# A change to a kernel

A Trainium2 kernel in Tile for eight cores. Each change is traced through the code before it is run; then its result is given, and at the end why.

## The inputs

From the reference program:

~~~python
D_MODEL = 1024
BATCH = 1
SEQ = 256
DEPTH = 1
POOL_WINDOWS = (2, 4, 8, 16)
POOL_GROUPS = 4
POOL_GROUP_DIM = 128
POOL_WIDTH = POOL_GROUPS * POOL_GROUP_DIM
SB_HEADS = 8
SB_HEAD_DIM = 64
SB_WIDTH = SB_HEADS * SB_HEAD_DIM
Q_BLOCK = 128
IN_COLS = POOL_WIDTH + 3 * SB_WIDTH + 2 * D_MODEL
N_EXPERTS = 32
TOP_K = 4
D_EXPERT = D_MODEL
SWIGLU_LIMIT = 7.0
SWIGLU_ALPHA = 1.702
EXPERT_BLOCK = 256
EPS = 1e-6
kernel_name = "hybrid_pool_stickbreaking_moe_block"
_drawn_inputs = setup_float32
def setup_float32(seed: int = 0) -> dict:
    key = jax.random.key(0)
    ks = jax.random.split(key, 20)
    f32 = jnp.float32
    nrm = lambda k, shape, fan_in: jax.random.normal(k, shape, f32) * (fan_in ** -0.5)
    L = DEPTH
    return {
        "x": jax.random.normal(ks[0], (BATCH, SEQ, D_MODEL), f32),
        "norm1_g": 1.0 + 0.05 * jax.random.normal(ks[1], (L, D_MODEL), f32),
        "w_in": nrm(ks[2], (L, D_MODEL, IN_COLS), D_MODEL),
        "q_norm_g": 1.0 + 0.05 * jax.random.normal(ks[3], (L, SB_HEAD_DIM), f32),
        "k_norm_g": 1.0 + 0.05 * jax.random.normal(ks[4], (L, SB_HEAD_DIM), f32),
        "w_pool_grp": nrm(ks[5], (L, POOL_GROUPS, POOL_GROUP_DIM, POOL_GROUP_DIM), POOL_GROUP_DIM),
        "pool_scale": 1.0 + 0.1 * jax.random.normal(ks[6], (L, POOL_WIDTH), f32),
        "w_pool_up": nrm(ks[7], (L, POOL_WIDTH, D_MODEL), POOL_WIDTH),
        "w_attn_up": nrm(ks[8], (L, SB_WIDTH, D_MODEL), SB_WIDTH),
        "w_out": nrm(ks[9], (L, D_MODEL, D_MODEL), D_MODEL),
        "norm2_g": 1.0 + 0.05 * jax.random.normal(ks[10], (L, D_MODEL), f32),
        "w_router": nrm(ks[11], (L, D_MODEL, N_EXPERTS), D_MODEL),
        "b_router": 0.01 * jax.random.normal(ks[12], (L, N_EXPERTS), f32),
        "w_gate_up": nrm(ks[13], (L, N_EXPERTS, D_MODEL, 2 * D_EXPERT), D_MODEL),
        "b_gate_up": 0.01 * jax.random.normal(ks[14], (L, N_EXPERTS, 2 * D_EXPERT), f32),
        "w_down": nrm(ks[15], (L, N_EXPERTS, D_EXPERT, D_MODEL), D_EXPERT),
        "b_down": 0.01 * jax.random.normal(ks[16], (L, N_EXPERTS, D_MODEL), f32),
    }
def setup_float32(seed=0):
    import zlib
    import numpy as np
    out = dict(_drawn_inputs(seed))
    spreads = {}
    factors = {'b_router': 3.474, 'b_gate_up': 8.0, 'b_down': 8.0, 'q_norm_g': 3.04}
    for name, (base, spread) in spreads.items():
        noise = np.random.default_rng([zlib.crc32(name.encode()), seed]).standard_normal(out[name].shape)
        drawn = base * np.exp(spread * noise) if base else spread * noise
        out[name] = __import__('jax').numpy.asarray(drawn.astype(out[name].dtype))
    for name, factor in factors.items():
        out[name] = (out[name] * factor).astype(out[name].dtype)
    return out
def setup_inputs():
    return {k: jnp.asarray(v).astype(jnp.bfloat16) for k, v in setup_float32(0).items()}
~~~

## The kernel

This version passes the check below. Parts that the changes do not touch are left out, as marked.

~~~python
import numpy as np
import concourse.bass as bass
from concourse import mybir
BF = mybir.dt.bfloat16
F16 = mybir.dt.float16
F32 = mybir.dt.float32
ALU = mybir.AluOpType
ACT = mybir.ActivationFunctionType
AX = mybir.AxisListType
GROUPS = [list(range(8))]
EPS = 1e-6
CAP = 64
DEPTH = 3
RING = 28
def input_shard_spec():
    ax = ("core_a", "core_b", "hbm")
    return {
        "w_pool_up": (None, None, ax),
        "w_attn_up": (None, None, ax),
        "w_out": (None, None, ax),
        "w_router": (None, ax, None),
        "w_gate_up": (None, ax, None, None),
        "b_gate_up": (None, ax, None),
        "w_down": (None, ax, None, None),
        "b_down": (None, ax, None),
    }
def kernel(tc, ins, outs):
    nc = tc.nc
    out = outs[0]
    SYNC = mybir.DependencyInfo(mybir.DependencyClass.Sync, mybir.DependencyReason.DATA)
    NOSYNC = mybir.DependencyInfo(mybir.DependencyClass.NoSync, mybir.DependencyReason.DATA)
# ... lines 32 to 35 left out
    core_tab = nc.inline_tensor(core_np, name="core_tab")
    with (
        tc.sbuf_pool(name="const", bufs=1) as cp,
        tc.sbuf_pool(name="ring", bufs=RING) as rp,
        tc.sbuf_pool(name="keep", bufs=1) as sp,
        tc.psum_pool(name="pm", bufs=8) as pm,
    ):
        t_cm = tc.sbuf_pool(name="early", bufs=1)
        tp = t_cm.__enter__()
        def ps(name, shape=(128, 512), dt=F32):
            return pm.tile(list(shape), dt, name=name, tag="m")
        nc.scalar.preload_act_table_set("natural_log_exp_and_others")
        pid = nc.sync.partition_id()
        vpid = nc.vector.partition_id()
        apid = nc.scalar.partition_id()
        x_sb = tp.tile([128, 2, 1024], BF, name="x_sb")
        for j in range(2):
            nc.sync.dma_start(out=x_sb[:, j, :], in_=ins["x"][0, j * 128:(j + 1) * 128, :])
        w_in = ins["w_in"]
        w_p = tp.tile([128, 8, 4, 64], BF, name="w_p")
        w_g = tp.tile([128, 8, 2, 128], BF, name="w_g")
        for m in range(4):
            nc.sync.dma_start(out=w_p[:, :, m, :], in_=w_in[0, :, bass.ds(pid * 64 + m * 512, 64)].rearrange("(k p) f -> p k f", p=128))
        for m in range(2):
            nc.sync.dma_start(out=w_g[:, :, m, :], in_=w_in[0, :, bass.ds(pid * 128 + 2048 + m * 1024, 128)].rearrange("(k p) f -> p k f", p=128))
        wgrp = tp.tile([128, 4, 128], BF, name="wgrp")
        nc.sync.dma_start(out=wgrp[:], in_=ins["w_pool_grp"][0].rearrange("g c d -> (g c) d").rearrange("(p k) d -> p k d", k=4))
        wpu = tp.tile([128, 4, 128], BF, name="wpu")
        nc.sync.dma_start(out=wpu[:], in_=ins["w_pool_up"][0].rearrange("(k p) f -> p k f", p=128))
        wau = tp.tile([128, 4, 128], BF, name="wau")
        nc.sync.dma_start(out=wau[:], in_=ins["w_attn_up"][0].rearrange("(p k) f -> p k f", k=4))
        wout = tp.tile([128, 8, 128], BF, name="wout")
        nc.sync.dma_start(out=wout[:], in_=ins["w_out"][0].rearrange("(p k) f -> p k f", k=8))
        va = sp.tile([128, 128], BF, name="va")
        vb = sp.tile([128, 128], BF, name="vb")
        nc.vector.memset(va[:], 0.0)
        nc.vector.memset(vb[:], 0.0)
        core_c = cp.tile([128, 2], F32, name="core_c")
        nc.scalar.dma_start(out=core_c[:], in_=core_tab[bass.ds(apid, 1), :, :].rearrange("a p c -> (a p) c"))
        nc.scalar.dma_start(out=va[0:8, :], in_=ins["norm1_g"][0].rearrange("(k p) -> k p", p=128))
        nc.scalar.dma_start(out=va[8:9, 0:64], in_=ins["q_norm_g"][:, :])
        nc.scalar.dma_start(out=va[9:10, 0:64], in_=ins["k_norm_g"][:, :])
        issued = []
        def piece(src, shape, name, depth=DEPTH):
            t = rp.tile(shape, BF, name=name, tag="w")
            ins_ = nc.sync.dma_start(out=t[:], in_=src)
            if len(issued) >= depth:
                tc.add_manual_dep(ins_.ins, issued[-depth].ins.name, SYNC, reason="depth")
            issued.append(ins_)
            return t
        wgu = {}
        for e in range(4):
            for k in range(8):
                wgu[e, k] = piece(ins["w_gate_up"][0, e, k * 128:(k + 1) * 128, :], [128, 2048], f"wgu{e}_{k}")
        wdn = {}
        down_order = [(c, e) for c in (0, 1) for e in range(4)] + [(2, 0), (2, 1), (3, 0), (3, 1), (2, 2), (2, 3), (3, 2), (3, 3)]
        ahead = 0
        for c, e in down_order:
            src = ins["w_down"][0, e, :, c * 256:(c + 1) * 256].rearrange("(k p) f -> p k f", p=128)
            cuts = {(2, 3): (0, 4, 8), (3, 2): (0, 4, 8), (3, 3): (0, 4, 6, 8)}.get((c, e), (0, 8))
            for k0, k1 in zip(cuts, cuts[1:]):
                if (c, e) == (2, 3) or (c == 3 and e > 1):
                    ahead += 1
                t = piece(src[:, k0:k1, :], [128, k1 - k0, 256], f"wdn{c}_{e}_{k0}", depth=DEPTH + ahead)
                for k in range(k0, k1):
                    wdn[c, e, k] = t[:, k - k0, :]
        ones = cp.tile([128, 128], F32, name="ones")
        nc.vector.memset(ones[:], 1.0)
        ident = cp.tile([128, 128], F32, name="ident")
        nc.gpsimd.affine_select(out=ident[:], in_=ones[:], pattern=[[1, 128]], compare_op=ALU.is_equal, fill=0.0, base=0, channel_multiplier=-1)
        id16 = cp.tile([128, 128], F16, name="id16")
        nc.vector.tensor_copy(id16[:], ident[:])
        idbf = cp.tile([128, 128], BF, name="idbf")
        nc.vector.tensor_copy(idbf[:], ident[:])
        epsc = cp.tile([128, 1], F32, name="epsc")
        nc.vector.memset(epsc[:], EPS)
        on16 = cp.tile([128, 128], F16, name="on16")
        nc.vector.memset(on16[:], 1.0)
        onbf = cp.tile([1, 128], BF, name="onbf")
        nc.vector.memset(onbf[:], 1.0)
        tr16 = cp.tile([128, 128], F16, name="tr16")
        nc.gpsimd.affine_select(out=tr16[:], in_=on16[:], pattern=[[1, 128]], compare_op=ALU.is_gt, fill=0.0, base=0, channel_multiplier=-1)
        ts16 = cp.tile([128, 128], F16, name="ts16")
        nc.gpsimd.affine_select(out=ts16[:], in_=on16[:], pattern=[[-1, 128]], compare_op=ALU.is_gt, fill=0.0, base=0, channel_multiplier=1)
        zbf = cp.tile([128, 128], BF, name="zbf")
        nc.vector.memset(zbf[:], 0.0)
        ngm = cp.tile([128, 128], BF, name="ngm")
        nc.gpsimd.affine_select(out=ngm[:], in_=zbf[:], pattern=[[1, 128]], compare_op=ALU.is_gt, fill=-1e30, base=0, channel_multiplier=-1)
        iotc = cp.tile([128, CAP], F32, name="iotc")
        nc.gpsimd.iota(iotc[:], pattern=[[1, CAP]], base=-4096, channel_multiplier=0, allow_small_or_imprecise_dtypes=True)
        iot4 = cp.tile([128, 4, CAP], F32, name="iot4")
        nc.gpsimd.iota(iot4[:, 0:3, :], pattern=[[0, 3], [1, CAP]], base=-4096, channel_multiplier=0, allow_small_or_imprecise_dtypes=True)
        nc.gpsimd.iota(iot4[:, 3, :].rearrange("p (b a m) -> p b a m", b=2, m=2), pattern=[[2, 2], [4, 16], [1, 2]], base=-4096, channel_multiplier=0, allow_small_or_imprecise_dtypes=True)
        diff = tp.tile([128, 2, 256], F32, name="diff")
        nc.gpsimd.iota(diff[:], pattern=[[-128, 2], [1, 256]], base=0, channel_multiplier=-1, allow_small_or_imprecise_dtypes=True)
        cnt = tp.tile([128, 256], F32, name="cnt")
        nc.gpsimd.iota(cnt[:], pattern=[[1, 256]], base=1, channel_multiplier=0, allow_small_or_imprecise_dtypes=True)
        mw = tp.tile([128, 2, 256], F32, name="mw")
        mw16 = tp.tile([128, 2, 256], F16, name="mw16")
# ... lines 135 to 144 left out
        wr = tp.tile([128, 32], BF, name="wr")
        nc.gpsimd.dma_start(out=wr[:], in_=ins["w_router"][0])
        br = sp.tile([1, 32], BF, name="br")
        nc.gpsimd.dma_start(out=br[:], in_=ins["b_router"][:, :])
        bdn = sp.tile([4, 1024], BF, name="bdn")
# ... lines 150 to 152 left out
        vta = cp.tile([128, 16], F32, name="vta")
        nc.vector.tensor_copy(vta[:], ps_va[:, 0:16])
        self32 = cp.tile([128, 16], F32, name="self32")
        nc.vector.tensor_reduce(out=self32[:], in_=ident[:].rearrange("p (r a) -> p a r", a=16), axis=AX.X, op=ALU.add)
        selr = cp.tile([128, 16], BF, name="selr")
        nc.vector.tensor_copy(selr[:], self32[:])
        iop = cp.tile([128, 1], F32, name="iop")
        nc.gpsimd.iota(iop[:], pattern=[[0, 1]], base=0, channel_multiplier=1, allow_small_or_imprecise_dtypes=True)
        own = cp.tile([128, 1], F32, name="own")
# ... lines 162 to 165 left out
        ss = tp.tile([128, 2], F32, name="ss")
        rs1 = tp.tile([128, 2], F32, name="rs1")
        hn = tp.tile([128, 2, 1024], F16, name="hn")
# ... lines 169 to 174 left out
        hT = tp.tile([128, 8, 256], F16, name="hT")
        for h in range(2):
# ... lines 177 to 181 left out
            for k4 in range(4):
                k = h * 4 + k4
                if k4 % 2:
                    nc.scalar.activation(hT[:, k, :], pt[:, k4, :], ACT.Copy, scale=vta[:, k:k + 1])
                else:
                    nc.vector.tensor_scalar(hT[:, k, :], pt[:, k4, :], vta[:, k:k + 1], None, op0=ALU.mult)
        def allgather(dst, src, pat, stream="ag", **sizes):
            with tc.collective(replica_groups=GROUPS, shared_outs=[dst], sems=1, stream=stream) as cc:
                (recv,) = cc.sems
                inc = cc.remote_dma_broadcast_einops(dst, src, remote_sem=recv, repeat=pat, sizes=sizes or None)
                cc.wait_inc(recv, inc, acquire=[dst])
                return cc.last_trigger
        last = []
        def pe(mm):
            if last:
                tc.add_manual_dep(mm.ins, last[0].ins.name, NOSYNC, reason="order")
            last[:] = [mm]
        ps_p4 = ps("ps_p4", [128, 2, 4, 64])
        for j in range(2):
            for k in range(8):
                nc.tensor.matmul(ps_p4[:, j, :, :], hT[:, k, j * 128:(j + 1) * 128], w_p[:, k, :, :], start=(k == 0), stop=(k == 7))
        qsq = tp.tile([128, 2, 2, 64], F32, name="qsq")
        nc.scalar.activation(qsq[:], ps_p4[:, :, 1:3, :], ACT.Square)
        uv = tp.tile([128, 2, 2, 64], F16, name="uv")
        nc.vector.tensor_copy(uv[:], ps_p4[:, :, 0::3, :])
        qr = tp.tile([128, 2, 2], F32, name="qr")
        nc.vector.tensor_reduce(out=qr[:], in_=qsq[:], axis=AX.X, op=ALU.add)
        nc.scalar.activation(qr[:], qr[:], ACT.Ln, bias=epsc[:], scale=1.0 / 64)
        nc.scalar.activation(qr[:], qr[:], ACT.Exp, scale=-0.5)
        qn = tp.tile([128, 2, 2, 64], F16, name="qn")
        nc.vector.tensor_tensor(qn[:], ps_p4[:, :, 1:3, :], qr[:].unsqueeze(3).broadcast_to([128, 2, 2, 64]), op=ALU.mult)
        ps_d = ps("ps_d", [64, 256])
        nc.tensor.matmul(ps_d[:, 0:128], uv[:, 0, 0, :], mw16[:, 0, 0:128], start=True, stop=True)
        nc.tensor.matmul(ps_d[:, 128:256], uv[:, 0, 0, :], mw16[:, 0, 128:256], start=True, stop=False)
        nc.tensor.matmul(ps_d[:, 128:256], uv[:, 1, 0, :], mw16[:, 1, 128:256], start=False, stop=True)
        dT = tp.tile([64, 256], F16, name="dT")
        nc.scalar.activation(dT[:], ps_d[:], ACT.Copy, scale=-1.0)
        dA = tp.tile([128, 4, 256], F16, name="dA")
        allgather(dA[:], dT[:], "R (a k) f -> S (R a) k f", k=4)
        sg = tp.tile([128, 2, 256], F32, name="sg")
        ps_g = ps("ps_g", [128, 2, 256])
        def gate(s):
            for k in range(8):
                pe(nc.tensor.matmul(ps_g[:, s, :], w_g[:, k, s, :], hT[:, k, :], start=(k == 0), stop=(k == 7)))
        ps_vb = ps("ps_vb", [128, 128], BF)
        nc.tensor.transpose(ps_vb[:], vb[:], idbf[:])
        vt = cp.tile([128, 96], F32, name="vt")
        nc.vector.tensor_copy(vt[:], ps_vb[:, 0:96])
        g2own = cp.tile([128, 1], F32, name="g2own")
        nc.vector.tensor_copy(g2own[:], vt[:, bass.ds(vpid, 1)])
        ps_t = ps("ps_t", [64, 2, 256], F16)
        for m in range(2):
            for j in range(2):
                pe(nc.tensor.transpose(ps_t[:, m, j * 128:(j + 1) * 128], qn[:, j, m, :], id16[:]))
        qk = tp.tile([64, 2, 256], F16, name="qk")
        nc.scalar.activation(qk[:, 0, :], ps_t[:, 0, :], ACT.Copy, scale=vta[0:64, 8:9])
        nc.vector.tensor_scalar(qk[:, 1, :], ps_t[:, 1, :], vta[0:64, 9:10], None, op0=ALU.mult)
        ps_z = ps("ps_z", [128, 384])
        pe(nc.tensor.matmul(ps_z[:, 0:128], qk[:, 1, 0:128], qk[:, 0, 0:128], start=True, stop=False))
        pe(nc.tensor.matmul(ps_z[:, 0:128], idbf[:], ngm[:], start=False, stop=True))
        pe(nc.tensor.matmul(ps_z[:, 128:256], qk[:, 1, 0:128], qk[:, 0, 128:256], start=True, stop=True))
        pe(nc.tensor.matmul(ps_z[:, 256:384], qk[:, 1, 128:256], qk[:, 0, 128:256], start=True, stop=False))
        pe(nc.tensor.matmul(ps_z[:, 256:384], idbf[:], ngm[:], start=False, stop=True))
        mixT = tp.tile([128, 4, 256], F16, name="mixT")
        ps_m = [ps(f"ps_m{g}", [128, 256]) for g in range(4)]
        for k in range(4):
            for g in range(4):
                pe(nc.tensor.matmul(ps_m[g][:], wgrp[32 * g:32 * g + 32, k, :], dA[32 * g:32 * g + 32, k, :], start=(k == 0), stop=(k == 3)))
        gate(0)
        za = tp.tile([128, 384], F32, name="za")
        nc.scalar.activation(za[:], ps_z[:], ACT.Abs, scale=0.125)
        nc.scalar.activation(za[:], za[:], ACT.Exp, scale=-1.0)
        nc.scalar.activation(za[:], za[:], ACT.Ln, bias=1.0)
        zp = tp.tile([128, 384], F32, name="zp")
        nc.vector.tensor_scalar(zp[:], ps_z[:], 0.125, 0.0, op0=ALU.mult, op1=ALU.max)
        lb = tp.tile([128, 384], F32, name="lb")
        nc.vector.tensor_scalar(lb[:], ps_z[:], 0.125, 0.0, op0=ALU.mult, op1=ALU.min)
        l1 = tp.tile([128, 384], F16, name="l1")
        nc.vector.scalar_tensor_tensor(l1[:], zp[:], 60000.0, za[:], op0=ALU.min, op1=ALU.add)
        nc.vector.tensor_tensor(lb[:], lb[:], za[:], op=ALU.subtract)
        ps_r = ps("ps_r", [128, 384])
        pe(nc.tensor.matmul(ps_r[:, 0:128], ts16[:], l1[:, 0:128], start=True, stop=True))
        pe(nc.tensor.matmul(ps_r[:, 256:384], ts16[:], l1[:, 256:384], start=True, stop=True))
        pe(nc.tensor.matmul(ps_r[:, 128:256], ts16[:], l1[:, 128:256], start=True, stop=False))
        pe(nc.tensor.matmul(ps_r[:, 128:256], on16[:], l1[:, 256:384], start=False, stop=True))
        le = nc.vector.tensor_tensor(lb[:], lb[:], ps_r[:], op=ALU.subtract)
        aT = tp.tile([128, 384], F16, name="aT")
        ae = nc.scalar.activation(aT[:], lb[:], ACT.Exp)
        ps_a = ps("ps_a", [64, 256])
        pe(nc.tensor.matmul(ps_a[:, 0:128], uv[:, 0, 1, :], aT[:, 0:128], start=True, stop=True))
        pe(nc.tensor.matmul(ps_a[:, 128:256], uv[:, 0, 1, :], aT[:, 128:256], start=True, stop=False))
        pe(nc.tensor.matmul(ps_a[:, 128:256], uv[:, 1, 1, :], aT[:, 256:384], start=False, stop=True))
        at = tp.tile([64, 256], F16, name="at")
        ac = nc.scalar.copy(at[:], ps_a[:])
        gate(1)
        atA = tp.tile([128, 4, 256], F16, name="atA")
        allgather(atA[:], at[:], "R (a k) f -> S (R a) k f", k=4)
        for g in range(4):
            mx = nc.vector.tensor_scalar(mixT[:, g, :], ps_m[g][:], vt[:, 8 + g:9 + g], None, op0=ALU.mult)
            tc.add_manual_dep(mx.ins, le.ins.name, NOSYNC, reason="order")
        for s in range(2):
            mi = nc.vector.tensor_scalar(sg[:, s, :], ps_g[:, s, :], -1.0, 80.0, op0=ALU.mult, op1=ALU.min)
            tc.add_manual_dep(mi.ins, le.ins.name, NOSYNC, reason="order")
            si = nc.scalar.activation(sg[:, s, :], sg[:, s, :], ACT.Exp)
            tc.add_manual_dep(si.ins, ac.ins.name, NOSYNC, reason="order")
            nc.scalar.activation(sg[:, s, :], sg[:, s, :], ACT.Ln, bias=1.0)
            nc.scalar.activation(sg[:, s, :], sg[:, s, :], ACT.Exp, scale=-1.0)
        ps_po = ps("ps_po", [128, 256])
        for g in range(4):
            pe(nc.tensor.matmul(ps_po[:], wpu[:, g, :], mixT[:, g, :], start=(g == 0), stop=(g == 3)))
        t1 = tp.tile([128, 256], F32, name="t1")
        nc.vector.tensor_tensor(t1[:], sg[:, 0, :], ps_po[:], op=ALU.mult)
        ps_ao = ps("ps_ao", [128, 256])
        for k in range(4):
            pe(nc.tensor.matmul(ps_ao[:], wau[:, k, :], atA[:, k, :], start=(k == 0), stop=(k == 3)))
        t2 = tp.tile([128, 256], F32, name="t2")
        nc.vector.tensor_tensor(t2[:], sg[:, 1, :], ps_ao[:], op=ALU.mult)
        mg = tp.tile([128, 256], F16, name="mg")
        nc.vector.tensor_tensor(mg[:], t1[:], t2[:], op=ALU.add)
        mgA = tp.tile([128, 8, 256], F16, name="mgA")
        allgather(mgA[:], mg[:], "R (a k) f -> S (R a) k f", k=8)
        xc = tp.tile([128, 2, 128], BF, name="xc")
        nc.vector.tensor_copy(xc[:], x_sb[:, :, bass.ds(vpid * 128, 128)])
        wrf = tp.tile([128, 32], F32, name="wrf")
        nc.vector.tensor_scalar(wrf[:], wr[:], g2own[:], None, op0=ALU.mult)
        ps_xt = ps("ps_xt", [128, 256])
        for j in range(2):
            nc.tensor.matmul(ps_xt[:, j * 128:(j + 1) * 128], xc[:, j, :], idbf[:], start=(j == 0), stop=False, skip_group_check=True)
        for s in range(8):
            nc.tensor.matmul(ps_xt[:], wout[:, s, :], mgA[:, s, :], start=False, stop=(s == 7), skip_group_check=True)
        ps_x1 = ps("ps_x1", [128, 2, 128])
        for j in range(2):
            nc.tensor.matmul(ps_x1[:, j, :], idbf[:], xc[:, j, :], start=True, stop=False)
            for s in range(8):
                nc.tensor.matmul(ps_x1[:, j, :], mgA[:, s, j * 128:(j + 1) * 128], wout[:, s, :], start=False, stop=(s == 7))
        x1g = tp.tile([128, 256], F32, name="x1g")
        x1s = tp.tile([128, 256], F32, name="x1s")
# ... lines 319 to 324 left out
        pk = tp.tile([128, 194], F32, name="pk")
        nc.scalar.copy(pk[:, 0:128].bitcast(BF), ps_x1[:].rearrange("p j c -> p (j c)"))
        nc.vector.tensor_copy(pk[:, 128:194], ps_lp[:].rearrange("p j c -> p (j c)"))
        pkA = sp.tile([128, 8, 194], F32, name="pkA")
        allgather(pkA[:], pk[:], "R p f -> S p R f")
        ps_br = ps("ps_br", [128, 32])
        nc.tensor.matmul(ps_br[:], onbf[:], br[:], start=True, stop=True)
        brB = tp.tile([128, 32], F32, name="brB")
        nc.vector.tensor_copy(brB[:], ps_br[:])
        ls = tp.tile([128, 2, 33], F32, name="ls")
        nc.vector.tensor_reduce(out=ls[:].rearrange("p j c -> p (j c)"), in_=pkA[:, :, 128:194].rearrange("p s f -> p f s"), axis=AX.X, op=ALU.add)
        rs2 = sp.tile([128, 2], F32, name="rs2")
        nc.scalar.activation(rs2[:], ls[:, :, 32], ACT.Ln, bias=epsc[:], scale=1.0 / 1024)
        nc.scalar.activation(rs2[:], rs2[:], ACT.Exp, scale=-0.5)
        lg = tp.tile([128, 2, 32], F32, name="lg")
        t8 = tp.tile([128, 2, 8], F32, name="t8")
        nm = tp.tile([128, 2], F32, name="nm")
        ex = sp.tile([128, 2, 32], F32, name="ex")
        mk = sp.tile([128, 2, 32], F32, name="mk")
        sm = sp.tile([128, 2], F32, name="sm")
# ... lines 345 to 351 left out
        mk16 = sp.tile([128, 2, 32], F16, name="mk16")
        m4 = tp.tile([128, 2, 4], F32, name="m4")
        m416 = tp.tile([128, 2, 4], F16, name="m416")
# ... lines 355 to 360 left out
        px = sp.tile([128, 2, 4], F32, name="px")
        nc.vector.scalar_tensor_tensor(px[:], m4[:], -4096.0, ps_p[:], op0=ALU.mult, op1=ALU.add)
        h2 = sp.tile([128, 2, 1024], F16, name="h2")
# ... lines 364 to 371 left out
        P = tp.tile([128, 2, 4, CAP], F16, name="P")
        for j in range(2):
            nc.vector.tensor_tensor(P[:, j, :, :], iot4[:], px[:, j, :].unsqueeze(2).broadcast_to([128, 4, CAP]), op=ALU.is_equal)
        xg = sp.tile([128, 8, 4 * CAP], F16, name="xg")
# ... lines 376 to 386 left out
        nmax = sp.tile([1, 1], F32, name="nmax")
        nc.vector.tensor_reduce(out=nmax[:], in_=ps_n[0:1, :], axis=AX.X, op=ALU.max)
        ngt = sp.tile([1, 3], F32, name="ngt")
        for r in range(3):
            nc.vector.tensor_scalar(ngt[:, r:r + 1], nmax[:], float(CAP * (r + 1)), None, op0=ALU.is_gt)
        nrf = sp.tile([1, 1], F32, name="nrf")
        nc.vector.tensor_reduce(out=nrf[:], in_=ngt[:], axis=AX.X, op=ALU.add)
        nri = sp.tile([1, 1], mybir.dt.int32, name="nri")
        nc.vector.tensor_copy(nri[:], nrf[:])
        base = sp.tile([128, 2, 1024], BF, name="base")
# ... lines 397 to 401 left out
        g4 = sp.tile([128, 2, 4], F32, name="g4")
# ... lines 403 to 405 left out
        g416 = sp.tile([128, 2, 4], F16, name="g416")
        nc.vector.tensor_copy(g416[:], g4[:])
        SG = tp.tile([128, 2, 4, CAP], F16, name="SG")
# ... lines 409 to 414 left out
        sgt = sp.tile([128, 2, 256], F16, name="sgt")
# ... lines 416 to 419 left out
        gT = sp.tile([4, 256], F16, name="gT")
# ... lines 421 to 424 left out
        def swiglu(b, pg, a):
            G = mp.tile([128, 8, CAP], F32, name="G", bufs=2)
            S = mp.tile([128, 8, CAP], F32, name="S", bufs=2)
            L = mp.tile([128, 8, CAP], F32, name="L", bufs=2)
            nc.vector.tensor_tensor(G[:], pg[0], b[:, 0:8].unsqueeze(2).broadcast_to([128, 8, CAP]), op=ALU.add)
            nc.vector.tensor_scalar(G[:], G[:], 7.0, None, op0=ALU.min)
            nc.scalar.activation(S[:], G[:], ACT.Sigmoid, scale=1.702)
            nc.vector.tensor_tensor(L[:], pg[1], b[:, 8:16].unsqueeze(2).broadcast_to([128, 8, CAP]), op=ALU.add)
            nc.vector.tensor_scalar(L[:], L[:], 7.0, -7.0, op0=ALU.min, op1=ALU.max)
            nc.vector.tensor_tensor(S[:], S[:], G[:], op=ALU.mult)
            nc.vector.scalar_tensor_tensor(a[:].rearrange("p j c -> p (j c)"), L[:].rearrange("p j c -> p (j c)"), 1.0, S[:].rearrange("p j c -> p (j c)"), op0=ALU.add, op1=ALU.mult)
        def overflow():
# ... lines 437 to 439 left out
            with tc.If(nr > 0):
                ext = mp.tile([128, 2, 1024], F32, name="ext")
                nc.vector.memset(ext[:], 0.0)
                wt = mp.tile([128, 2048], BF, name="wt")
                P2 = mp.tile([128, 2, CAP], F16, name="P2")
                SG2 = mp.tile([128, 2, CAP], F16, name="SG2")
                xg2 = mp.tile([128, 8, CAP], F16, name="xg2")
                xgk = mp.tile([128, CAP], F16, name="xgk")
                gu2 = mp.tile([128, 16, CAP], F32, name="gu2")
                bb = mp.tile([128, 16], F32, name="bb")
                sgt2 = mp.tile([64, 256], F16, name="sgt2")
                act2 = mp.tile([128, 8, CAP], F16, name="act2")
                yx = mp.tile([64, 256], BF, name="yx")
                pg = [ps(f"ph{h}", [128, 8, CAP]) for h in range(2)]
                ps_x = ps("ps_x", [128, 256])
                ps_y = ps("ps_y", [64, 256])
                ps_t2 = ps("ps_t2", [64, 256], F16)
                with tc.For_i(0, nr):
                    nc.vector.tensor_scalar(px[:], px[:], float(CAP), None, op0=ALU.subtract)
                    with tc.For_i(0, 4) as e:
# ... lines 460 to 479 left out
                        for c in range(4):
# ... lines 481 to 485 left out
                            for j in range(2):
                                nc.tensor.matmul(ps_x[:], sgt2[:, j * 128:(j + 1) * 128], yx[:], start=True, stop=True)
                                blk = ext[:, j, c * 256:(c + 1) * 256]
                                nc.vector.tensor_tensor(blk, blk, ps_x[:], op=ALU.add)
                nc.vector.tensor_tensor(base[:], base[:], ext[:], op=ALU.add)
        def all_slots():
            nc.vector.tensor_copy(mk16[:], mk[:])
            ps_pa = ps("ps_pa", [128, 2, 32])
            nc.tensor.matmul(ps_pa[:, 0, :], tr16[:], mk16[:, 0, :], start=True, stop=True)
            nc.tensor.matmul(ps_pa[:, 1, :], on16[:], mk16[:, 0, :], start=True, stop=False)
            nc.tensor.matmul(ps_pa[:, 1, :], tr16[:], mk16[:, 1, :], start=False, stop=True)
            pxa = mp.tile([128, 2, 32], F32, name="pxa")
            nc.vector.scalar_tensor_tensor(pxa[:], mk[:], -4096.0, ps_pa[:], op0=ALU.mult, op1=ALU.add)
            ga = mp.tile([128, 2, 32], F32, name="ga")
            for j in range(2):
                nc.vector.tensor_scalar(ga[:, j, :], ex[:, j, :], sm[:, j:j + 1], None, op0=ALU.mult)
            shp = [128, 8, CAP]
            for e in (2, 3):
                sga[e] = mp.tile([128, 2, 8, CAP], F16, name=f"sga{e}", tag=f"sy{e}")
                for j in range(2):
                    t = sga[e][:, j, :, :]
                    nc.vector.tensor_tensor(t, iotc[:].unsqueeze(1).broadcast_to(shp), pxa[:, j, e::4].unsqueeze(2).broadcast_to(shp), op=ALU.is_equal)
                    nc.gpsimd.tensor_tensor(t, t, ga[:, j, e::4].unsqueeze(2).broadcast_to(shp), op=ALU.mult)
        def all_scatter(e):
            ps_s = ps(f"ps_s{e}", [128, 4, 256], F16)
            for k in range(4):
                for j in range(2):
                    pe(nc.tensor.transpose(ps_s[:, k, j * 128:(j + 1) * 128], sga[e][:, j, :, k::4].rearrange("p r a -> p (r a)"), id16[:]))
            sgta[e] = mp.tile([128, 4, 256], F16, name=f"sgta{e}")
            nc.scalar.copy(sgta[e][:], ps_s[:])
        act = {}
        sga = {}
        sgta = {}
        for e in range(4):
# ... lines 520 to 524 left out
            act[e] = sp.tile([128, 8, CAP], F16, name=f"act{e}")
            if e == 0:
                overflow()
            swiglu(vt[:, 32 + 16 * e:48 + 16 * e], [t[:] for t in pg], act[e])
            if e == 1:
                all_slots()
        last.clear()
        def warm(t, n):
            for i in range(n):
                pe(nc.tensor.matmul(t[:], idbf[:], base[:, 0, 0:256], start=True, stop=True))
        def send(c):
            po = mp.tile([128, 512], BF, name=f"po{c}", tag="po", bufs=3)
            nc.scalar.copy(po[:, 0:256], pso[c][0][:])
            nc.vector.tensor_copy(po[:, 256:512], pso[c][1][:])
            rv[c] = mp.tile([128, 512], BF, name=f"rv{c}")
            with tc.collective(replica_groups=GROUPS, shared_outs=[rv[c][:]], sems=1, stream=f"aa{c}") as cc:
                (recv,) = cc.sems
                inc = cc.remote_dma_broadcast_einops(rv[c][:], po[:], remote_sem=recv, rearrange="R (S a) f -> S (R a) f")
                cc.wait_inc(recv, inc, acquire=[rv[c][:]])
        def collect(c, eng):
            ps_q = ps(f"ps_q{c}", [16, 512])
            pe(nc.tensor.matmul(ps_q[:], selr[:], rv[c][:], start=True, stop=True))
            rd = mp.tile([16, 512], BF, name=f"rd{c}")
            if eng is nc.scalar:
                nc.scalar.copy(rd[:], ps_q[:])
            else:
                held[:] = [nc.vector.tensor_copy(rd[:], ps_q[:])]
            return rd
        def gather(c, rd):
            f = mp.tile([128, 2, 256], BF, name=f"fn{c}")
            trig = allgather(f[:].rearrange("p j f -> p (j f)"), rd[:], "R a f -> S (R a) f", stream=f"ag{c}")
            tc.add_manual_dep(trig.ins, sent[-1].ins.name, NOSYNC, reason="order")
            sent.append(trig)
            return f
        def begin(c):
            pso[c] = [ps(f"ps_o{c}_{j}", [128, 256]) for j in range(2)]
            for j in range(2):
                pe(nc.tensor.matmul(pso[c][j][:], idbf[:], base[:, j, c * 256:(c + 1) * 256], start=True, stop=False))
                pe(nc.tensor.matmul(pso[c][j][:], gT[:, j * 128:(j + 1) * 128], bdn[:, c * 256:(c + 1) * 256], start=False, stop=False))
        def pair(c, q, n=0):
            ps_y = ps(f"ps_y{c}_{q}", [128, 256])
            warm(ps_y, n)
            for k in range(8):
                for h in range(2):
                    e = 2 * q + h
                    pe(nc.tensor.matmul(ps_y[h * 64:(h + 1) * 64, :], act[e][:, k, :], wdn[c, e, k], start=(k == 0), stop=(k == 7)))
            ysb[c, q] = mp.tile([128, 256], BF, name=f"ysb{c}_{q}", tag="ysb", bufs=4)
            nc.vector.tensor_copy(ysb[c, q][:], ps_y[:])
        def scatter(c, q, stop=False):
            for j in range(2):
                pe(nc.tensor.matmul(pso[c][j][:], sgt[:, q, j * 128:(j + 1) * 128], ysb[c, q][:], start=False, stop=stop))
        def spread(h, ps_y):
            yl = mp.tile([128, 256], BF, name=f"yl{h}")
            nc.scalar.copy(yl[h * 64:(h + 1) * 64, :], ps_y)
            n = h + 1
            for b in range(n):
                r = 64 // n
                t = mp.tile([128, 4 // n, 256], BF, name=f"ya{h}{b}", tag=f"sy{2 + b}{h}" if h else "sy2")
                trig = allgather(t[:], yl[h * 64 + b * r:h * 64 + (b + 1) * r, :], "R (a k) f -> S (R a) k f", stream=f"ya{h}{b}", k=4 // n)
                sent.append(trig)
                for k in range(4 // n):
                    ya.append(t[:, k, :])
        rv, ysb, pso = {}, {}, {}
        ya = []
        held, sent = [], []
        begin(0)
        pair(0, 0)
        begin(1)
        all_scatter(2)
        scatter(0, 0)
        pair(1, 0)
        all_scatter(3)
        pair(0, 1)
        scatter(1, 0)
        begin(2)
        scatter(0, 1, True)
        send(0)
        pair(1, 1, 4)
        begin(3)
        pair(2, 0, 4)
        pair(3, 0, 4)
        scatter(1, 1, True)
        send(1)
        scatter(2, 0)
        rd0 = collect(0, nc.scalar)
        scatter(3, 0, True)
        send(3)
        pair(2, 1, 4)
        ps_l = [ps(f"ps_y3_{2 + h}", [128, 256]) for h in range(2)]
        warm(ps_l[0], 2)
        for h in range(2):
            rows = ps_l[h][h * 64:(h + 1) * 64, :]
            for k in range(8):
                pe(nc.tensor.matmul(rows, act[2 + h][:, k, :], wdn[3, 2 + h, k], start=(k == 0), stop=(k == 7)))
                if (h, k) == (0, 3):
                    scatter(2, 1, True)
                    send(2)
                    warm(ps_l[1], 2)
            spread(h, rows)
        ps_f = [ps(f"ps_f{j}", [128, 256]) for j in range(2)]
        f3 = gather(3, collect(3, nc.scalar))
        f0 = gather(0, rd0)
        f1 = gather(1, collect(1, nc.scalar))
        f2 = gather(2, collect(2, nc.vector))
        def add(j, i):
            pe(nc.tensor.matmul(ps_f[j][:], sgta[2 + i // 4][:, i % 4, j * 128:(j + 1) * 128], ya[i], start=(i == 0), stop=(i == 7)))
        for i0, i1 in ((0, 4), (4, 6)):
            for j in range(2):
                for i in range(i0, i1):
                    add(j, i)
        for j in range(2):
            pe(nc.tensor.matmul(ps_f[j][:], idbf[:], f3[:, j, :], start=False, stop=False))
        for j in range(2):
            for i in (6, 7):
                add(j, i)
        fin = mp.tile([128, 2, 256], BF, name="fin")
        nc.vector.tensor_copy(fin[:, 0, :], ps_f[0][:])
        fc = nc.scalar.copy(fin[:, 1, :], ps_f[1][:])
        for c, f in ((0, f0), (1, f1), (3, fin), (2, f2)):
            st = (nc.scalar if c == 2 else nc.sync).dma_start(out=out[0, :, c * 256:(c + 1) * 256].rearrange("(j p) f -> p j f", j=2), in_=f[:])
            if c == 0:
                tc.add_manual_dep(st.ins, held[0].ins.name, SYNC, reason="the last exchanges go first")
            if c == 2:
                tc.add_manual_dep(st.ins, fc.ins.name, NOSYNC, reason="order")
        m_cm.__exit__(None, None, None)
~~~

## The check

Each version is built for the chip and then run in the instruction-level simulator with its race detector on. The run must end, and the outputs must be finite and agree with the reference within bounds. A version can fail by a data race, a semaphore race, a deadlock, NaN or inf, wrong values, a read of memory that it has not written, or a refusal by the build. The simulator fills memory that was never written with NaN and refuses most reads of bytes that still belong to an earlier tile. Tile gives a tile its slot at its first write; tiles of one tag take their slots in the order in which the code first writes them, while other ready work may be reordered; a deadlock over slots is found when the kernel is built.

## Change 1, to the kernel above

~~~diff
--- before.py
+++ after.py
@@ -15,8 +15,6 @@
 def input_shard_spec():
     ax = ("core_a", "core_b", "hbm")
     return {
-        "w_pool_up": (None, None, ax),
-        "w_attn_up": (None, None, ax),
         "w_out": (None, None, ax),
         "w_router": (None, ax, None),
         "w_gate_up": (None, ax, None, None),
@@ -53,19 +51,20 @@
             nc.sync.dma_start(out=x_sb[:, j, :], in_=ins["x"][0, j * 128:(j + 1) * 128, :])
         w_in = ins["w_in"]
         w_p = tp.tile([128, 8, 4, 64], BF, name="w_p")
-        w_g = tp.tile([128, 8, 2, 128], BF, name="w_g")
+        w_g = tp.tile([128, 8, 256], BF, name="w_g")
         for m in range(4):
             nc.sync.dma_start(out=w_p[:, :, m, :], in_=w_in[0, :, bass.ds(pid * 64 + m * 512, 64)].rearrange("(k p) f -> p k f", p=128))
-        for m in range(2):
-            nc.sync.dma_start(out=w_g[:, :, m, :], in_=w_in[0, :, bass.ds(pid * 128 + 2048 + m * 1024, 128)].rearrange("(k p) f -> p k f", p=128))
+        nc.sync.dma_start(out=w_g[:], in_=w_in[0, :, bass.ds(pid * 256 + 2048, 256)].rearrange("(k p) f -> p k f", p=128))
         wgrp = tp.tile([128, 4, 128], BF, name="wgrp")
         nc.sync.dma_start(out=wgrp[:], in_=ins["w_pool_grp"][0].rearrange("g c d -> (g c) d").rearrange("(p k) d -> p k d", k=4))
         wpu = tp.tile([128, 4, 128], BF, name="wpu")
-        nc.sync.dma_start(out=wpu[:], in_=ins["w_pool_up"][0].rearrange("(k p) f -> p k f", p=128))
         wau = tp.tile([128, 4, 128], BF, name="wau")
-        nc.sync.dma_start(out=wau[:], in_=ins["w_attn_up"][0].rearrange("(p k) f -> p k f", k=4))
+        for c in range(4):
+            nc.sync.dma_start(out=wpu[:, :, c * 32:(c + 1) * 32], in_=ins["w_pool_up"][0, :, bass.ds(pid * 32 + c * 256, 32)].rearrange("(k p) f -> p k f", p=128))
+        for c in range(4):
+            nc.sync.dma_start(out=wau[:, :, c * 32:(c + 1) * 32], in_=ins["w_attn_up"][0, :, bass.ds(pid * 32 + c * 256, 32)].rearrange("(p k) f -> p k f", k=4))
         wout = tp.tile([128, 8, 128], BF, name="wout")
-        nc.sync.dma_start(out=wout[:], in_=ins["w_out"][0].rearrange("(p k) f -> p k f", k=8))
+        wov = ins["w_out"][0].rearrange("(c r a k) f -> r c a (k f)", c=4, r=8, a=4)
         va = sp.tile([128, 128], BF, name="va")
         vb = sp.tile([128, 128], BF, name="vb")
         nc.vector.memset(va[:], 0.0)
@@ -77,6 +76,9 @@
         nc.scalar.dma_start(out=va[9:10, 0:64], in_=ins["k_norm_g"][:, :])
         issued = []
         def piece(src, shape, name, depth=DEPTH):
+            if len(issued) == 1:
+                for r in range(8):
+                    nc.sync.dma_start(out=wout[r * 16:(r + 1) * 16, :, :].rearrange("(c a) k f -> c a (k f)", c=4), in_=wov[r])
             t = rp.tile(shape, BF, name=name, tag="w")
             ins_ = nc.sync.dma_start(out=t[:], in_=src)
             if len(issued) >= depth:
@@ -219,10 +221,12 @@
         dA = tp.tile([128, 4, 256], F16, name="dA")
         allgather(dA[:], dT[:], "R (a k) f -> S (R a) k f", k=4)
         sg = tp.tile([128, 2, 256], F32, name="sg")
+        sg16 = tp.tile([128, 512], F16, name="sg16")
+        sgA = tp.tile([128, 512], F16, name="sgA")
         ps_g = ps("ps_g", [128, 2, 256])
         def gate(s):
             for k in range(8):
-                pe(nc.tensor.matmul(ps_g[:, s, :], w_g[:, k, s, :], hT[:, k, :], start=(k == 0), stop=(k == 7)))
+                pe(nc.tensor.matmul(ps_g[:, s, :], w_g[:, k, s::2], hT[:, k, :], start=(k == 0), stop=(k == 7)))
         ps_vb = ps("ps_vb", [128, 128], BF)
         nc.tensor.transpose(ps_vb[:], vb[:], idbf[:])
         vt = cp.tile([128, 96], F32, name="vt")
@@ -252,7 +256,7 @@
         nc.scalar.activation(za[:], ps_z[:], ACT.Abs, scale=0.125)
         nc.scalar.activation(za[:], za[:], ACT.Exp, scale=-1.0)
         nc.scalar.activation(za[:], za[:], ACT.Ln, bias=1.0)
-        zp = tp.tile([128, 384], F32, name="zp")
+        zp = tp.tile([128, 384], F32, name="zp", tag="zp")
         nc.vector.tensor_scalar(zp[:], ps_z[:], 0.125, 0.0, op0=ALU.mult, op1=ALU.max)
         lb = tp.tile([128, 384], F32, name="lb")
         nc.vector.tensor_scalar(lb[:], ps_z[:], 0.125, 0.0, op0=ALU.mult, op1=ALU.min)
@@ -285,21 +289,29 @@
             si = nc.scalar.activation(sg[:, s, :], sg[:, s, :], ACT.Exp)
             tc.add_manual_dep(si.ins, ac.ins.name, NOSYNC, reason="order")
             nc.scalar.activation(sg[:, s, :], sg[:, s, :], ACT.Ln, bias=1.0)
-            nc.scalar.activation(sg[:, s, :], sg[:, s, :], ACT.Exp, scale=-1.0)
-        ps_po = ps("ps_po", [128, 256])
-        for g in range(4):
-            pe(nc.tensor.matmul(ps_po[:], wpu[:, g, :], mixT[:, g, :], start=(g == 0), stop=(g == 3)))
-        t1 = tp.tile([128, 256], F32, name="t1")
-        nc.vector.tensor_tensor(t1[:], sg[:, 0, :], ps_po[:], op=ALU.mult)
-        ps_ao = ps("ps_ao", [128, 256])
-        for k in range(4):
-            pe(nc.tensor.matmul(ps_ao[:], wau[:, k, :], atA[:, k, :], start=(k == 0), stop=(k == 3)))
-        t2 = tp.tile([128, 256], F32, name="t2")
-        nc.vector.tensor_tensor(t2[:], sg[:, 1, :], ps_ao[:], op=ALU.mult)
-        mg = tp.tile([128, 256], F16, name="mg")
-        nc.vector.tensor_tensor(mg[:], t1[:], t2[:], op=ALU.add)
+            nc.scalar.activation(sg16[:, s * 256:(s + 1) * 256], sg[:, s, :], ACT.Exp, scale=-1.0)
+        with tc.collective(replica_groups=GROUPS, shared_outs=[sgA[:]], sems=1, stream="gt") as cc:
+            (recv,) = cc.sems
+            inc = cc.remote_dma_broadcast_einops(sgA[:], sg16[:], remote_sem=recv, rearrange="R (S a) f -> S (R a) f")
+            cc.wait_inc(recv, inc, acquire=[sgA[:]])
+        ps_po = ps("ps_po", [128, 2, 256])
+        ps_ao = ps("ps_ao", [128, 2, 256])
+        for s in range(2):
+            for g in range(4):
+                pe(nc.tensor.matmul(ps_po[0:64, s, :], wpu[:, g, s::2], mixT[:, g, :], start=(g == 0), stop=(g == 3)))
+        for s in range(2):
+            for k in range(4):
+                pe(nc.tensor.matmul(ps_ao[64:128, s, :], wau[:, k, s::2], atA[:, k, :], start=(k == 0), stop=(k == 3)))
+        t1 = tp.tile([64, 512], F16, name="t1", tag="zp")
+        nc.vector.tensor_tensor(t1[:], sgA[0:64, :], ps_po[0:64, :, :].rearrange("p s f -> p (s f)"), op=ALU.mult)
+        t2 = tp.tile([64, 2, 256], F16, name="t2")
+        mg = tp.tile([64, 512], F16, name="mg")
+        for s in range(2):
+            h = slice(s * 256, s * 256 + 256)
+            nc.vector.tensor_tensor(t2[:, s, :], sgA[64:128, h], ps_ao[64:128, s, :], op=ALU.mult)
+            nc.vector.tensor_tensor(mg[:, h], t1[:, h], t2[:, s, :], op=ALU.add)
         mgA = tp.tile([128, 8, 256], F16, name="mgA")
-        allgather(mgA[:], mg[:], "R (a k) f -> S (R a) k f", k=8)
+        allgather(mgA[:].rearrange("p (k s) f -> p k (s f)", s=2), mg[:], "R (a k) f -> S (R a) k f", k=4)
         xc = tp.tile([128, 2, 128], BF, name="xc")
         nc.vector.tensor_copy(xc[:], x_sb[:, :, bass.ds(vpid * 128, 128)])
         wrf = tp.tile([128, 32], F32, name="wrf")
@@ -529,9 +541,6 @@
             if e == 1:
                 all_slots()
         last.clear()
-        def warm(t, n):
-            for i in range(n):
-                pe(nc.tensor.matmul(t[:], idbf[:], base[:, 0, 0:256], start=True, stop=True))
         def send(c):
             po = mp.tile([128, 512], BF, name=f"po{c}", tag="po", bufs=3)
             nc.scalar.copy(po[:, 0:256], pso[c][0][:])
@@ -561,9 +570,8 @@
             for j in range(2):
                 pe(nc.tensor.matmul(pso[c][j][:], idbf[:], base[:, j, c * 256:(c + 1) * 256], start=True, stop=False))
                 pe(nc.tensor.matmul(pso[c][j][:], gT[:, j * 128:(j + 1) * 128], bdn[:, c * 256:(c + 1) * 256], start=False, stop=False))
-        def pair(c, q, n=0):
+        def pair(c, q):
             ps_y = ps(f"ps_y{c}_{q}", [128, 256])
-            warm(ps_y, n)
             for k in range(8):
                 for h in range(2):
                     e = 2 * q + h
@@ -599,33 +607,30 @@
         begin(2)
         scatter(0, 1, True)
         send(0)
-        pair(1, 1, 4)
+        pair(1, 1)
         begin(3)
-        pair(2, 0, 4)
-        pair(3, 0, 4)
+        pair(2, 0)
+        pair(3, 0)
         scatter(1, 1, True)
         send(1)
         scatter(2, 0)
         rd0 = collect(0, nc.scalar)
         scatter(3, 0, True)
         send(3)
-        pair(2, 1, 4)
-        ps_l = [ps(f"ps_y3_{2 + h}", [128, 256]) for h in range(2)]
-        warm(ps_l[0], 2)
+        pair(2, 1)
+        ps_l = [ps(f"ps_y3_{2 + h}", [128, 256])[h * 64:(h + 1) * 64, :] for h in range(2)]
         for h in range(2):
-            rows = ps_l[h][h * 64:(h + 1) * 64, :]
             for k in range(8):
-                pe(nc.tensor.matmul(rows, act[2 + h][:, k, :], wdn[3, 2 + h, k], start=(k == 0), stop=(k == 7)))
+                pe(nc.tensor.matmul(ps_l[h], act[2 + h][:, k, :], wdn[3, 2 + h, k], start=(k == 0), stop=(k == 7)))
                 if (h, k) == (0, 3):
                     scatter(2, 1, True)
                     send(2)
-                    warm(ps_l[1], 2)
-            spread(h, rows)
-        ps_f = [ps(f"ps_f{j}", [128, 256]) for j in range(2)]
+            spread(h, ps_l[h])
         f3 = gather(3, collect(3, nc.scalar))
         f0 = gather(0, rd0)
         f1 = gather(1, collect(1, nc.scalar))
         f2 = gather(2, collect(2, nc.vector))
+        ps_f = [ps(f"ps_f{j}", [128, 256]) for j in range(2)]
         def add(j, i):
             pe(nc.tensor.matmul(ps_f[j][:], sgta[2 + i // 4][:, i % 4, j * 128:(j + 1) * 128], ya[i], start=(i == 0), stop=(i == 7)))
         for i0, i1 in ((0, 4), (4, 6)):
~~~

### Trace

1. Hunks in order.
   - `input_shard_spec`: `w_pool_up` and `w_attn_up` become whole on every core.
   - `w_g` becomes [128, 8, 256], one load at `pid * 256 + 2048`.
   - `wpu` and `wau` are filled by four 32-column loads each.
   - `wout` is loaded by eight DMAs inside `piece`, through `wov`.
   - `sg16` and `sgA` are new; `gate` takes `s::2`.
   - `zp` gets the tag "zp".
   - The gate product is rebuilt: a collective on stream "gt", half-height `ps_po` and `ps_ao`, `t1` under tag "zp", `mg` [64, 512], gather of `mgA` with k=4.
   - `warm` is removed everywhere; `ps_l` holds slices; `ps_f` is created later.

2. Which gate columns does a core compute? Core R holds columns R*256 to R*256+255 of the 2048 gate columns. `w_g[:, k, s::2]` selects 128 columns, so `ps_g[m, s, :]` is column R*256 + 2m + s. Cores 0 to 3 hold the pool gate, cores 4 to 7 the attention gate. The last core reads 2048+1792 to 4095, and IN_COLS is 512+1536+2048 = 4096, so the load ends inside the tensor.

3. Does the exchange deliver matching columns? `rearrange="R (S a) f -> S (R a) f"` has a=16. Core S gets from R the rows m = S*16+a at partition R*16+a, which is column R*256 + S*32 + 2a + s. Partition 0 is R=0, a=0; partition 70 is R=4, a=6; partition 127 is R=7, a=15. All 128 partitions and 512 elements of `sgA` are written before a read, held by `cc.wait_inc(recv, inc, acquire=[sgA[:]])`. `sg16` is filled by the two Exp calls, one per half.

4. Do the up-projections agree? `wpu[:, :, c*32:(c+1)*32]` holds columns c*256 + pid*32 onward. `wpu[:, g, s::2]` gives output row c*16+a for column c*256 + pid*32 + 2a + s: exactly `sgA[0:64]`. `wau` is the same, placed in rows 64 to 127, exactly `sgA[64:128]`. With the shards gone, the widest index is 7*32+3*256+31 = 1023. The row orders `(k p)` and `(p k)` are unchanged, so `mixT` and `atA` still match.

5. PSUM: `ps_po` and `ps_ao` are 2*256*4 = 2048 bytes, one bank each. Is a partial sum lost when s=1 starts? The four matmuls of s=0 finish issuing before s=1, held by `pe`, and nothing adds to s=0 later. The Trainium skill's PSUM page says `first_mm` clears bits, not data, so s=0 survives. The M=64 output at partition 64 is a column tile at a multiple of 32. The vector reads follow both halves in the code, and Tile orders accesses of two engines to one bank of a tensor.

6. Vector operands: `t1` and `t2` each read one SBUF and one PSUM input, starting at 0 and 64 respectively. `t2` is written at partition 0 from inputs at 64; the start is a quadrant boundary and no lane count exceeds 64. The final add takes `t1` and `t2`, both at 0, so no pair of SBUF inputs starts in different quadrants. Half-precision outputs hold bounded gates times projections; no sum is accumulated in that type outside PSUM except the one elementwise add.

7. Tag "zp": `zp` is 1536 bytes, `t1` 1024. The last reader of `zp` is the `l1` instruction. `t1` depends on `ps_po`, hence on `mixT`, which is ordered after `le`, hence after `l1`. The single slot is free by then, so no cycle arises. Growth is about 1024+1024+512-1024 = 1536 bytes in `early`; the full sum cannot be formed.

8. Does `mgA` meet `wout`? Source row p = 4a'+k goes to partition R*16+a', slot k, with both s in it; the view makes this slot 2k+s. Row p is c = a'//4, a = (a'%4)*4+k. The column is c*256 + R*32 + (a'%4)*8 + 2k + s. `wov` splits rows as c*256 + r*32 + a*8 + k, placed at partition r*16 + c*4 + a, slot k. Test R=3, a'=6, k=2, s=1: column 256+96+16+5 = 373, at partition 54, slot 5; `wov` with c=1, r=3, a=2, k=5 gives 256+96+16+5 = 373. The contraction is consistent.

9. The `wout` DMA: its destination view is `"(c a) k f -> c a (k f)"`. Does a later dim step partitions? Yes: c steps 4 rows and a steps 1 row. The Trainium skill's DMA page warns that a non-leading dim stepping whole partitions mis-addresses. Here, though, [4 rows, 4] then [1 row, 4] is one uniform run of 16 partitions, so this side collapses to [row, 16], [1, 1024], with dim 0 the only partition step. The warned example `(k p) f -> p k f` cannot collapse. Whether the builder performs the collapse is not shown; if it does not, stray writes would leave parts of `wout` unwritten. This place stays a residual risk. Eight loads cover partitions 0 to 127.

10. Is `wout` loaded once? `len(issued) == 1` is true only in the second `piece` call; that call appends, making 2. The DMAs sit outside `issued`, so the depth links keep their indices. Tile waits for them before the `ps_xt` reads.

11. Collectives: "gt" takes one semaphore and has its own stream, and its send reads only the local `sg16`; the `mgA` exchange follows on data. Each core runs the same sequence, with no circular wait visible.

12. Removal of `warm`: every warming matmul had `start=True` and was overwritten by a later start. `pair` still writes both 64-row halves over k=0..7 before `ysb` reads all 128 rows. Each `ps_l[h]` is written and read only on its own 64 rows. `ps_l[1]` is now first written after the h=0 chain, with no other bank's first write between. The `ps_f` banks were first written in `add`, after the collects, so moving their creation changes no slot order. No printed call passes a third argument to `pair`.

13. Weighing: the column maps, exchange, banks and tag close by arithmetic. The riskiest new access is the split-partition `wout` destination; its view `"(c a) k f -> c a (k f)"` over `wout[r * 16:(r + 1) * 16, :, :]` is a single contiguous partition run. No certain fault is found, so a pass is forecast, with that DMA as the main doubt.

Verdict before the run: it passes the check (chance of passing: 70 in 100).

### Result

The version read memory that it had not written, or went out of bounds.

~~~text
concourse.bass_interp.WorkerFailure: Worker process crashed during simulation: 1 (exit code 1), 2 (exit code 1), 3 (exit code 1), 4 (exit code 1), 6 (exit code 1), 7 (exit code 1), 8 (exit code 1)
Worker 1 raised ValueError: wout_138: access pattern [[4096, 4], [1, 4096]] at element offset 0, with 2-byte elements, spans bytes [0, 8192) of each partition, counted from the tensor's first byte there, but the tensor's bytes there are [0, 2048). On trn2 a run past the end does not wrap into the next partition: it lands on whatever is allocated after the tensor in the same one. Keep the access inside the tensor, or allocate one tensor that covers the whole range
(The other workers' errors are in this exception's `raised`, and on stderr.)
~~~

## Trying a fix

The message names `wout_138`: pattern [[4096, 4], [1, 4096]] spans 8192 bytes, but the tensor has 8*128*2 = 2048 bytes per partition. The new destination view `"(c a) k f -> c a (k f)"` has c stepping four rows of 1024 elements. Its a, stepping one row, joined the contiguous (k f) into one run of 4096, instead of joining c as step 9 of the trace hoped. Only dim 0 can choose partitions, so each of four partitions would be overrun. Element offset 0 fits r = 0, the first load. A repair can put one run of partitions in dim 0 and keep partition r*16 + c*4 + a. One load per (r, c) does this and leaves `mgA` and `wov` unchanged. No other printed new DMA splits the partition axis on the SBUF side.

~~~diff
--- before.py
+++ after.py
@@ -79,5 +79,6 @@
             if len(issued) == 1:
                 for r in range(8):
-                    nc.sync.dma_start(out=wout[r * 16:(r + 1) * 16, :, :].rearrange("(c a) k f -> c a (k f)", c=4), in_=wov[r])
+                    for c in range(4):
+                        nc.sync.dma_start(out=wout[r * 16 + c * 4:r * 16 + (c + 1) * 4, :, :].rearrange("p k f -> p (k f)"), in_=wov[r, c])
             t = rp.tile(shape, BF, name=name, tag="w")
             ins_ = nc.sync.dma_start(out=t[:], in_=src)
~~~

Each destination is now four consecutive partitions with 1024 elements in each, so its span is exactly 2048 bytes. The 32 loads cover 128 partitions once, and the source rows c*256 + r*32 + a*8 + k stay as they were. There are 24 more DMAs, but no more space. A later fault in the exchange of `sgA`, the half-height tiles or `mgA` could have been hidden, though their column arithmetic closes. Chance of passing: 86 in 100.

The patched version passed the check.

The patched version passed, so nothing else failed behind the first fault. It was not run on a chip. The patch cures the fault and keeps the change, at the cost of 24 more loads. "No other printed new DMA splits the partition axis on the SBUF side" is false: the collectives' source patterns `"R (S a) f"` and `"R (a k) f"` split it, and the check accepts them. Reordering the `mgA` gather together with the `wout` source is another place.

## Why change 1 failed

The deciding rule stands on the Trainium skill's DMA page: the partition comes from dim 0 alone, and later steps continue inside that partition's row. Only a destination walked through a DGE shape register is exempt. Before the change, one load wrote `wout[:]` with its 128 partitions whole in dim 0, and only the DRAM side was regrouped. A chip would not refuse the faulty loads: the page says that such a DMA builds and runs, and puts data in unrelated SBUF bytes.

The trace in hindsight. Step 9 failed. It cited the page's warning, then held that "[4 rows, 4] then [1 row, 4] is one uniform run of 16 partitions, so this side collapses to [row, 16], [1, 1024]". A merge with dim 0 was assumed. The printed view keeps `c` as a separate dim 0.

The step's remark that `(k p) f -> p k f` "cannot collapse" did not separate the cases, since the page warns against every non-leading dim that steps whole partitions, with the one exemption named above. Its closing claim, "Eight loads cover partitions 0 to 127", is false too: each load's dim 0 names four partitions, so the eight loads name 32. In the patched version 32 loads of four partitions each name all 128.

Step 13 repeated the error as "a single contiguous partition run". Step 8 checked the intended mapping correctly, and the patched version keeps that mapping with legal destinations.

Step 12's claim that every warming matmul "was overwritten by a later start" is too wide. The warming of `ps_l[0]` and `ps_l[1]` wrote 128 rows and each later chain only 64 of them. The other rows were never read, so its removal is still harmless.

To carry over. When a change regroups an SBUF tensor's partition axis in a `dma_start` operand, write out the step and count of each dim: if any dim after the first steps a whole row, that operand runs past its row instead of reaching the next partition, unless it is a destination walked through a DGE shape register.
